# Hybrid layer: dilated attention, SSD scan, pooling, gated merge, embedding gate

A Trainium2 kernel in Tile, and a series of changes to it. Each change is traced through the code, then its result is given.

The kernel runs a list of `jobs`, each a hook or a matrix product whose weights arrive on `nc.sync` in `raw` tiles and are split by `A` and by `V` or `G` into F32R `hi` and `lo` parts, so that `product` lets `PE` accumulate three products per contraction tile. Every weight entry ends in `tick()`, which advances one generator from `tasks` and one from `other`; attention, the SSD scan, norms and operand splits are interleaved with the matmuls in this way, and `flush` runs them out where a job needs them complete. Intermediate data lives in [128, 512] tiles of tag "t", 2 KiB per partition each, with `NT` slots, while the normalised input fills two 32 KiB tiles of tag "H" that the merged result later takes over. PSUM is divided into three "s" and five "g" tiles of one bank each. Reads, writes and slot reuse are ordered by tracked dependencies, and a slot returns only after every accessor of its tile.

## The inputs

The reference program's inputs, by name, type and shape:

~~~text
x: float32 [1, 512, 2048]
p: float32 [1, 1, 512, 256]
norm_g: float32 [1, 2048]
w_in: float32 [1, 2048, 20512]
conv_w: float32 [1, 4, 3072]
conv_b: float32 [1, 3072]
dt_bias: float32 [1, 32]
a_log: float32 [1, 32]
d_skip: float32 [1, 32]
ssd_norm_g: float32 [1, 2048]
w_br_ssd: float32 [1, 2048, 2048]
pool_w: float32 [1, 4, 512, 512]
pool_scale: float32 [1, 2048]
w_br_pool: float32 [1, 2048, 2048]
q_norm_g: float32 [1, 128]
k_norm_g: float32 [1, 128]
w_br_attn: float32 [1, 512, 2048]
w_out: float32 [1, 2048, 2048]
ple_norm_g: float32 [1, 2048]
w_ple_gate: float32 [1, 2048, 2048]
w_ple_proj: float32 [1, 256, 2048]
~~~

## The kernel

This version passes the check below.

~~~python
from collections import deque
from contextlib import ExitStack
import concourse.bass as bass
import concourse.tile as tile
from concourse import mybir
from concourse.masks import make_identity
from concourse._compat import with_exitstack
F32 = mybir.dt.float32
F32R = mybir.dt.float32r
AF = mybir.ActivationFunctionType
ALU = mybir.AluOpType
AX = mybir.AxisListType
PSUM = bass.MemoryType.PSUM
DRAM = bass.MemoryType.DRAM
L = 512
D = 2048
NT = 54
EPS = 1e-6
NEG = -3e38
SCALE = 128.0 ** -0.5
Z_SSD, XBC, BM, CM, DT = 0, 2048, 4096, 4608, 5120
U_POOL, Z_POOL, QO, KO, VO, Z_ATT, GATES = 5152, 7200, 9248, 10784, 12320, 13856, 14368
WINDOWS = (2, 4, 8, 16)
DIL = (1, 4, 4)
@with_exitstack
def hybrid_kernel(ctx: ExitStack, tc: tile.TileContext, x, p, norm_g, w_in, conv_w, conv_b, dt_bias, a_log,
                  d_skip, ssd_norm_g, w_br_ssd, pool_w, pool_scale, w_br_pool, q_norm_g, k_norm_g, w_br_attn,
                  w_out, ple_norm_g, w_ple_gate, w_ple_proj, out):
    nc = tc.nc
    V, A, G, PE = nc.vector, nc.scalar, nc.gpsimd, nc.tensor
    x, out = x[0], out[0]
    p, w_in, conv_w = p[0, 0], w_in[0], conv_w[0]
    w_br_ssd, pool_w, w_br_pool, w_br_attn = w_br_ssd[0], pool_w[0], w_br_pool[0], w_br_attn[0]
    w_out, w_ple_gate, w_ple_proj = w_out[0], w_ple_gate[0], w_ple_proj[0]
    const = ctx.enter_context(tc.tile_pool(name="const", bufs=1))
    big = ctx.enter_context(tc.tile_pool(name="big", bufs=2))
    tp = ctx.enter_context(tc.tile_pool(name="tp", bufs=NT))
    wp = ctx.enter_context(tc.tile_pool(name="wp", bufs=3))
    psum = ctx.enter_context(tc.tile_pool(name="psum", bufs=3, space=PSUM))
    dram = ctx.enter_context(tc.tile_pool(name="dram", bufs=1, space=DRAM))
    ctx.enter_context(tc.manual_schedule())
    def T(name="t", dtype=F32):
        return tp.tile([128, L], dtype, name=name, tag="t")
    def PS():
        return psum.tile([128, L], F32, name="ps", tag="s", bufs=3)
    def PG():
        return psum.tile([128, L], F32, name="pg", tag="g", bufs=5)
    def rows(t):
        return slice(t * 128, (t + 1) * 128)
    tasks, other = deque(), deque()
    now = {"t": 0}
    def step(q):
        while q:
            try:
                next(q[0])
                return
            except StopIteration:
                q.popleft()
    def tick():
        now["t"] += 1
        step(tasks)
        step(other)
    def flush():
        while tasks or other:
            tick()
    def fresh(t0, n):
        while now["t"] < t0 + n:
            yield
    plan, raws, parts = [], {}, {}
    state = {"dma": 0, "split": 0}
    EARLY = 6
    def load(n):
        while state["dma"] <= n and state["dma"] < len(plan):
            src, k, c = plan[state["dma"]]
            t = wp.tile([128, k, c], F32, name="raw", tag="raw", bufs=2)
            nc.sync.dma_start(out=t, in_=src.rearrange("(k p) c -> p k c", p=128))
            raws[state["dma"]] = t
            state["dma"] += 1
    def split(n):
        while state["split"] <= n and state["split"] < len(plan):
            i = state["split"]
            load(i)
            r = raws.pop(i)
            _, k, c = plan[i]
            if c == 32:
                hl = wp.tile([128, k, 2 * c], F32R, name="hi", tag="hi")
                A.copy(hl[:, :, 0:c], r)
                V.tensor_sub(hl[:, :, c:], r, hl[:, :, 0:c].bitcast(F32))
                parts[i] = hl
            else:
                hi = wp.tile([128, k, c], F32R, name="hi", tag="hi")
                lo = wp.tile([128, k, c], F32R, name="lo", tag="lo")
                A.copy(hi, r)
                (G if 1 < i < EARLY else V).tensor_tensor(lo, r, hi.bitcast(F32), op=ALU.subtract)
                parts[i] = (hi, lo)
            state["split"] += 1
            load(i + 2)
    jobs = []
    def product(ps, lh, ll, rh, rl, first, last):
        PE.matmul(ps, lhsT=lh, rhs=rh, start=first, stop=False)
        PE.matmul(ps, lhsT=lh, rhs=rl, start=False, stop=False)
        PE.matmul(ps, lhsT=ll, rhs=rh, start=False, stop=last)
    def job_a(w, c0, kn, xk, evac, pre=None, post=None):
        es = []
        for e in range(kn // 2):
            plan.append((w[e * 256:(e + 1) * 256, c0:c0 + L], 2, L))
            es.append(len(plan) - 1)
        def run():
            ps = {}
            for e, idx in enumerate(es):
                split(idx + (1 if idx < 4 else 2))
                hi, lo = parts.pop(idx)
                for t in range(4):
                    if e == 0:
                        ps[t] = PG()
                    for k in range(2):
                        kt = 2 * e + k
                        xh, xl = xk(kt, t)
                        product(ps[t], xh, xl, hi[:, k], lo[:, k], kt == 0, kt == kn - 1)
                if e == len(es) - 1:
                    for t in range(4):
                        evac(t, ps[t])
                    if post:
                        post()
                tick()
        jobs.append((pre, run))
    def job_b(w, c0, kn, xk, evac, pre=None, post=None, tiles=2):
        es = []
        for e in range(kn // 4):
            plan.append((w[e * 512:(e + 1) * 512, c0:c0 + tiles * 128], 4, tiles * 128))
            es.append(len(plan) - 1)
        def run():
            ps = {}
            for e, idx in enumerate(es):
                split(idx + 2)
                hi, lo = parts.pop(idx)
                for n in range(tiles):
                    if e == 0:
                        ps[n] = PG()
                    for k in range(4):
                        kt = 4 * e + k
                        xh, xl = xk(kt)
                        product(ps[n], hi[:, k, rows(n)], lo[:, k, rows(n)], xh, xl, kt == 0, kt == kn - 1)
                if e == len(es) - 1:
                    for n in range(tiles):
                        evac(n, ps[n])
                    if post:
                        post()
                tick()
        jobs.append((pre, run))
    def hook(f):
        jobs.append((f, lambda: None))
    ident = const.tile([128, 128], F32, name="ident")
    make_identity(nc, ident)
    cols = const.tile([128, 188], F32, name="cols")
    SG, PSC, PLG, CB, QK, CW, DSK = 0, 16, 32, 48, 72, 76, 172
    small = const.tile([128, 160], F32, name="small")
    small_at = {"n": 0}
    def sm(n):
        a = small_at["n"]
        small_at["n"] += n
        assert small_at["n"] <= 160
        return small[:, a:a + n]
    ss16, rt16 = sm(16), sm(16)
    ss16b, rt16b = sm(16), sm(16)
    scr16, scr16b = sm(16), sm(16)
    def rsqrt(dst, src, tmp, inv_n):
        V.tensor_scalar(src, src, inv_n, EPS, op0=ALU.mult, op1=ALU.add)
        A.activation(tmp, src, AF.Sqrt)
        V.reciprocal(dst, tmp)
        V.tensor_mul(tmp, dst, dst)
        V.tensor_mul(tmp, tmp, src)
        V.tensor_scalar(tmp, tmp, -0.5, 1.5, op0=ALU.mult, op1=ALU.add)
        V.tensor_mul(dst, dst, tmp)
    def split_to(hi, lo, src):
        A.copy(hi, src)
        V.tensor_sub(lo, src, hi.bitcast(F32))
    def split_scaled(hi, lo, ps, col):
        A.activation(hi, ps, AF.Identity, scale=col)
        V.scalar_tensor_tensor(lo, ps, col, hi.bitcast(F32), op0=ALU.mult, op1=ALU.subtract)
    def row_bcast(ap1, n, off=0):
        return bass.AP(tensor=ap1.tensor, offset=ap1.offset + off, ap=[[0, 128], [1, n]])
    ple_d = dram.tile([L, D], F32, name="ple_d")
    pT = {}
    def load_p():
        pt = []
        for i in range(2):
            t = T("p")
            nc.sync.dma_start(out=t.rearrange("q (t c) -> q t c", t=2),
                              in_=p[i * 256:(i + 1) * 256, :].rearrange("(t q) c -> q t c", q=128))
            pt.append(t)
        return pt
    xt = [[T("x") for _ in range(4)] for _ in range(4)]
    def load_xt(t):
        for j in range(4):
            nc.sync.dma_start(out=xt[t][j], in_=x[rows(t), j * L:(j + 1) * L])
    def load_columns():
        va, vb = T("va"), T("vb")
        V.memset(va[0:80, 0:128], 0.0)
        for o, ap, n in ((SG, ssd_norm_g, 16), (PSC, pool_scale, 16), (PLG, ple_norm_g, 16), (CB, conv_b, 24),
                         (QK, q_norm_g, 1), (QK + 1, k_norm_g, 1)):
            G.dma_start(out=va[o:o + n, 0:128], in_=ap[0].rearrange("(r c) -> r c", c=128))
        G.dma_start(out=vb[0:96, 0:128], in_=conv_w.rearrange("k (r c) -> (k r) c", c=128))
        for i in range(2):
            G.dma_start(out=cols[64 * i:64 * i + 64, DSK:DSK + 16],
                        in_=bass.AP(tensor=d_skip.tensor, offset=d_skip.offset + i, ap=[[0, 64], [2, 16]]))
        yield
        yield
        ps = PS()
        PE.transpose(ps[:, 0:76], va[0:76, 0:128], ident[0:76, 0:76])
        PE.transpose(ps[:, 128:224], vb[0:96, 0:128], ident[0:96, 0:96])
        V.tensor_copy(cols[:, 0:76], ps[:, 0:76])
        V.tensor_copy(cols[:, CW:CW + 96], ps[:, 128:224])
        V.tensor_mul(cols[:, QK + 2:QK + 3], cols[:, QK:QK + 1], cols[:, QK + 1:QK + 2])
    def col(o):
        return cols[:, o:o + 1]
    Hh = big.tile([128, 16, L], F32R, name="hh", tag="H")
    Hl = big.tile([128, 16, L], F32R, name="hl", tag="H")
    HT = [Hh, Hl]
    gb = []
    def warm(n):
        ps = PG()
        for _ in range(n):
            PE.matmul(ps[:, 0:128], lhsT=ident, rhs=ident, start=True, stop=True)
    def start():
        grow = T("grow")
        nc.sync.dma_start(out=grow[0:4], in_=norm_g.rearrange("o (r c) -> (o r) c", c=L))
        pt = load_p()
        load(0)
        load_xt(0)
        load(1)
        load_xt(1)
        load_xt(2)
        A.activation(scr16[:, 0:1], ident[:, 0:1], AF.Sqrt)
        def g_rows(j):
            ps = PG()
            PE.matmul(ps, lhsT=ident[0:4, j:j + 1].to_broadcast([4, 128]), rhs=grow[0:4], start=True, stop=True)
            gb.append(T("gb"))
            A.copy(gb[j], ps)
        warm(4)
        for kt in range(2):
            ps = PS()
            for t in range(4):
                c = (t % 2) * 256 + kt * 128
                PE.transpose(ps[:, rows(t)], pt[t // 2][:, c:c + 128], ident)
            pT[kt] = T("ph", F32R), T("pl", F32R)
            split_to(*pT[kt], ps)
        split(0)
        g_rows(0)
        g_rows(1)
        for j in range(2, 4):
            gb.append(T("gb"))
            G.dma_start(out=gb[j], in_=row_bcast(norm_g, L, j * L))
        load_xt(3)
    def x_sq(t):
        for j in range(4):
            sq = T("sq")
            A.activation(sq, xt[t][j], AF.Square, accum_out=ss16[:, 4 * t + j:4 * t + j + 1])
    def x_scale(t):
        V.tensor_reduce(rt16b[:, t:t + 1], ss16[:, 4 * t:4 * t + 4], axis=AX.X, op=ALU.add)
        rsqrt(rt16[:, t:t + 1], rt16b[:, t:t + 1], scr16[:, t:t + 1], 1.0 / D)
        for j in range(4):
            if j >= 2:
                G.tensor_scalar(xt[t][j], xt[t][j], rt16[:, t:t + 1], 1.0, op0=ALU.mult, op1=ALU.mult)
                G.tensor_tensor(xt[t][j], xt[t][j], gb[j], op=ALU.mult)
            else:
                V.scalar_tensor_tensor(xt[t][j], xt[t][j], rt16[:, t:t + 1], gb[j], op0=ALU.mult, op1=ALU.mult)
    def x_turn(t):
        for j in range(4):
            ps = PS()
            for k in range(4):
                PE.transpose(ps[:, rows(k)], xt[t][j][:, rows(k)], ident)
            pv = ps.rearrange("q (k c) -> q k c", k=4)
            hv, lv = Hh[:, 4 * j:4 * j + 4, rows(t)], Hl[:, 4 * j:4 * j + 4, rows(t)]
            A.copy(hv, pv)
            V.tensor_sub(lv, pv, hv.bitcast(F32))
    def x_norm():
        split(2)
        x_scale(1)
        x_sq(2)
        yield
        x_turn(0)
        split(3)
        x_scale(2)
        x_sq(3)
        yield
        x_turn(1)
        split(4)
        x_scale(3)
        yield
        x_turn(2)
        x_turn(3)
    def hk(kt):
        return HT[0][:, kt], HT[1][:, kt]
    def hkt(kt, t):
        return HT[0][:, kt, rows(t)], HT[1][:, kt, rows(t)]
    def ple_evac(j):
        def f(t, ps):
            o = T("ple")
            if t % 4:
                V.tensor_copy(o, ps)
            else:
                A.copy(o, ps)
            nc.sync.dma_start(out=ple_d[rows(t), j * L:(j + 1) * L], in_=o)
        return f
    hook(start)
    hook(lambda: (x_sq(0), split(1), x_scale(0), x_sq(1)))
    hook(lambda: tasks.append(x_norm()))
    for j in range(4):
        job_a(w_ple_proj, j * L, 2, lambda kt, t: (pT[kt][0][:, rows(t)], pT[kt][1][:, rows(t)]), ple_evac(j))
    hook(flush)
    hook(lambda: tasks.append(load_columns()))
    qT, kT, vv, oo, stat = {}, {}, {}, {}, {}
    masks = {}
    def make_masks():
        m = T("mask")
        masks["t"] = m
        G.memset(m, 0.0)
        G.affine_select(out=m[:, 0:128], in_=m[:, 0:128], compare_op=ALU.is_ge, fill=NEG, base=0,
                        pattern=[[1, 128]], channel_multiplier=-1)
        G.affine_select(out=m[:, 128:256], in_=m[:, 128:256], compare_op=ALU.is_ge, fill=NEG, base=0,
                        pattern=[[-1, 128]], channel_multiplier=1)
        G.affine_select(out=m[:, 256:384], in_=m[:, 256:384], compare_op=ALU.is_ge, fill=NEG, base=0,
                        pattern=[[-1, 128]], channel_multiplier=1)
        v = m[:, 384:388]
        V.tensor_reduce(v, ident.rearrange("q (a c) -> q c a", c=4), axis=AX.X, op=ALU.max)
        V.tensor_scalar(v, v, -NEG, NEG, op0=ALU.mult, op1=ALU.add)
        mv = m[:, 256:384].rearrange("q (a c) -> q a c", c=4)
        V.tensor_tensor(mv, mv, v[:, None, :].to_broadcast([128, 32, 4]), op=ALU.min)
    def qk_evac(raw, ss):
        def f(t, ps):
            q, sq = T("q"), T("sq")
            A.copy(q, ps)
            G.tensor_tensor(sq, q, q, op=ALU.mult)
            V.tensor_reduce(ss[:, 4 * t:4 * t + 4], sq.rearrange("q (h d) -> q h d", h=4), axis=AX.X, op=ALU.add)
            raw[t] = q
        return f
    def qk_norm(gi, raw, ss, rt, tmp, dst, is_k):
        rsqrt(rt, ss, tmp, 1.0 / 128)
        for t in range(4):
            qv = raw[t].rearrange("q (h d) -> q h d", h=4)
            V.tensor_mul(qv, qv, rt[:, 4 * t:4 * t + 4][:, :, None].to_broadcast([128, 4, 128]))
        yield
        yield
        r = DIL[gi]
        for h in range(4):
            ps = PS()
            for t in range(4):
                PE.transpose(ps[:, rows(t)], raw[t][:, rows(h)], ident)
            o = T("kT" if is_k else "qT")
            ov, iv = o, ps
            if r > 1:
                ov = o.rearrange("q (r i) -> q i r", r=r)
                iv = ps.rearrange("q (i r) -> q i r", r=r)
            if is_k:
                A.activation(ov, iv, AF.Identity, scale=col(QK + 2))
            else:
                A.copy(ov, iv)
            dst[gi, h] = o
            if h % 2 == 1:
                yield
    def attn_core(gi, t0):
        yield from fresh(t0, 2)
        nm, den = stat[gi]
        r = DIL[gi]
        for h in range(4):
            oo[gi, h] = T("o")
        for b in range(4):
            wide = gi == 0 and b > 0
            kw = 256 if wide else 128
            nh = L // kw
            k0 = (b - 1) * 128 if wide else b * 128
            if gi == 2:
                mask = masks["t"][:, 256:384]
            elif wide:
                mask = masks["t"][:, 0:256]
            else:
                mask = masks["t"][:, 128:256]
            es = []
            mx = sm_mx[:, 0:4]
            for z in range(4 // nh):
                ps = PS()
                for hh in range(nh):
                    h = z * nh + hh
                    PE.matmul(ps[:, hh * kw:(hh + 1) * kw], lhsT=qT[gi, h][:, rows(b)],
                              rhs=kT[gi, h][:, k0:k0 + kw], start=True, stop=True)
                e = T("e")
                ev = e.rearrange("q (h k) -> q h k", h=nh)
                V.tensor_add(ev, ps.rearrange("q (h k) -> q h k", h=nh),
                             mask[:, None, :].to_broadcast([128, nh, kw]))
                V.tensor_reduce(mx[:, z * nh:(z + 1) * nh], ev, axis=AX.X, op=ALU.max)
                es.append(e)
            V.tensor_scalar(nm[:, 4 * b:4 * b + 4], mx, -SCALE, None, op0=ALU.mult)
            for z in range(4 // nh):
                for hh in range(nh):
                    c = 4 * b + z * nh + hh
                    ev = es[z][:, hh * kw:(hh + 1) * kw]
                    A.activation(ev, ev, AF.Exp, bias=nm[:, c:c + 1], scale=SCALE, accum_out=den[:, c:c + 1])
            yield
            ets = []
            for z in range(4 // nh):
                ps = PS()
                for i in range(4):
                    PE.transpose(ps[:, rows(i)], es[z][:, rows(i)], ident)
                et = T("et")
                if z == 0:
                    A.copy(et, ps)
                else:
                    V.tensor_copy(et, ps)
                ets.append(et)
            yield
            ps = PS()
            for h in range(4):
                z, hh = divmod(h, nh)
                nk = kw // 128
                for kb in range(nk):
                    PE.matmul(ps[:, rows(h)], lhsT=vv[gi, k0 // 128 + kb][:, rows(h)],
                              rhs=ets[z][:, rows(hh * nk + kb)], start=kb == 0, stop=kb == nk - 1)
            for h in range(4):
                if gi == 0:
                    ov, iv = oo[gi, h][:, rows(b)], ps[:, rows(h)]
                else:
                    ov, iv = oo[gi, h].rearrange("q (i r) -> q r i", r=4)[:, b], ps[:, rows(h)]
                if h % 2:
                    V.tensor_copy(ov, iv)
                else:
                    A.copy(ov, iv)
            yield
        if gi == 2:
            other.append(combine())
    sm_mx = sm(4)
    for gi in range(3):
        stat[gi] = (sm(16), sm(16)) if gi == 0 else None
    st_more = const.tile([128, 64], F32, name="st_more")
    stat[1] = (st_more[:, 0:16], st_more[:, 16:32])
    stat[2] = (st_more[:, 32:48], st_more[:, 48:64])
    hook(make_masks)
    def v_perm(gi):
        def f(kt, t):
            if gi == 0:
                return hkt(kt, t)
            return tuple(HT[i][:, kt].rearrange("q (i r) -> q r i", r=4)[:, t] for i in range(2))
        return f
    def v_evac(gi):
        def f(t, ps):
            v = T("v")
            if t % 2:
                V.tensor_copy(v, ps)
            else:
                A.copy(v, ps)
            vv[gi, t] = v
        return f
    def attention(gi):
        rq, rk = {}, {}
        job_a(w_in, QO + gi * L, 16, hkt, qk_evac(rq, ss16),
              post=lambda: tasks.append(qk_norm(gi, rq, ss16, rt16, scr16, qT, False)))
        job_a(w_in, KO + gi * L, 16, hkt, qk_evac(rk, ss16b),
              post=lambda: tasks.append(qk_norm(gi, rk, ss16b, rt16b, scr16b, kT, True)))
        job_a(w_in, VO + gi * L, 16, v_perm(gi), v_evac(gi), post=lambda: tasks.append(attn_core(gi, now["t"])))
    for gi in range(3):
        attention(gi)
    zs_att, Ya = {}, {}
    def za_evac(j):
        def f(n, ps):
            z = T("za")
            A.activation(z, ps, AF.Silu)
            zs_att[2 * j + n] = z
        return f
    w_d = dram.tile([12, L], F32, name="w_d")
    def combine():
        rw = {}
        for gi in range(3):
            r = DIL[gi]
            for s in range(2):
                ps = PS()
                for b in range(4):
                    PE.transpose(ps[0:4, rows(b)], stat[gi][s][:, 4 * b:4 * b + 4], ident)
                o = T("st")
                ov, iv = o[0:4], ps[0:4]
                if r > 1:
                    ov = ov.rearrange("q (i r) -> q r i", r=r)
                    iv = iv.rearrange("q (r i) -> q r i", r=r)
                A.copy(ov, iv)
                rw[gi, s] = o
            yield
        m = T("mn")
        V.tensor_tensor(m[0:4], rw[0, 0][0:4], rw[1, 0][0:4], op=ALU.min)
        V.tensor_tensor(m[0:4], m[0:4], rw[2, 0][0:4], op=ALU.min)
        for gi in range(3):
            V.tensor_sub(rw[gi, 0][0:4], m[0:4], rw[gi, 0][0:4])
            A.activation(rw[gi, 0][0:4], rw[gi, 0][0:4], AF.Exp)
            G.tensor_tensor(rw[gi, 1][0:4], rw[gi, 0][0:4], rw[gi, 1][0:4], op=ALU.mult)
        yield
        z = rw[0, 1]
        V.tensor_add(z[0:4], z[0:4], rw[1, 1][0:4])
        V.tensor_add(z[0:4], z[0:4], rw[2, 1][0:4])
        for i in range(4):
            V.reciprocal(z[0:4, rows(i)], z[0:4, rows(i)])
            yield
        for gi in range(3):
            V.tensor_mul(rw[gi, 0][0:4], rw[gi, 0][0:4], z[0:4])
            G.dma_start(out=w_d[4 * gi:4 * gi + 4, :], in_=rw[gi, 0][0:4])
        yield
        yield
        for h in range(4):
            for gi in range(3):
                wb = T("wb")
                nc.sync.dma_start(out=wb, in_=row_bcast(w_d, L, (4 * gi + h) * L))
                rw[gi, h, "b"] = wb
            yield
            for gi in range(3):
                (V if gi == 0 else G).tensor_tensor(oo[gi, h], oo[gi, h], rw[gi, h, "b"], op=ALU.mult)
            yield
            o = oo[0, h]
            V.tensor_add(o, o, oo[1, h])
            V.tensor_add(o, o, oo[2, h])
            V.tensor_mul(o, o, zs_att[h])
            Ya[h] = o
    for j in range(2):
        job_b(w_in, Z_ATT + j * 256, 16, hk, za_evac(j))
    conv = {}
    def conv_evac(ct0):
        def f(n, ps):
            ct = ct0 + n
            a = T("cv")
            A.activation(a, ps, AF.Identity, bias=col(CB + ct), scale=col(CW + 72 + ct))
            for s in range(1, 4):
                V.scalar_tensor_tensor(a[:, s:], ps[:, :L - s], col(CW + (3 - s) * 24 + ct), a[:, s:],
                                       op0=ALU.mult, op1=ALU.add)
            A.activation(a, a, AF.Silu)
            conv[ct] = a
        return f
    dts = {}
    acT_d = dram.tile([128, 128], F32, name="acT_d")
    eaT_d = dram.tile([128, 128], F32, name="eaT_d")
    def dt_prep():
        d0 = T("dt0")
        dts["bias"], dts["a"] = d0[:, 0:32], d0[:, 32:64]
        dts["d0"] = d0
        for o, ap in ((0, dt_bias), (32, a_log)):
            nc.sync.dma_start(out=d0[:, o:o + 32], in_=row_bcast(ap, 32))
        A.activation(dts["a"], dts["a"], AF.Exp)
        c = T("tri")
        dts["c"] = c
        G.memset(c, 1.0)
        G.affine_select(out=c[:, 0:128], in_=c[:, 0:128], compare_op=ALU.is_ge, fill=0.0, base=0,
                        pattern=[[1, 128]], channel_multiplier=-1)
        dts["tri"], dts["one"] = c[:, 0:128], c[:, 128:256]
    hook(dt_prep)
    def dt_evac(ps):
        o = T("dtf")
        A.copy(o[0:64], ps[0:64])
        other.append(dt_task(o))
    def dt_task(o):
        d1, d2 = T("dt1"), T("dt2")
        d0 = dts["d0"]
        dt, da, acum, ea = (d1[:, rows(i)] for i in range(4))
        dec, etot, t1, t2 = (d2[:, rows(i)] for i in range(4))
        t3, t4 = d0[:, rows(1)], d0[:, rows(2)]
        dts.update(dt=dt, acum=acum, ea=ea, dec=dec, etot=etot)
        yield
        yield
        ps = PS()
        for c in range(4):
            PE.transpose(ps[:, c * 64:c * 64 + 64], o[0:64, rows(c)], ident[0:64, 0:64])
        cv = lambda a: a.rearrange("q (c h) -> q c h", c=4)
        bc = lambda a: a[:, None, :].to_broadcast([128, 4, 32])
        pv = ps[:, 0:256].rearrange("q (c s h) -> q c s h", c=4, s=2)
        V.tensor_tensor(cv(t1), pv[:, :, 0], bc(dts["bias"]), op=ALU.add)
        V.tensor_tensor(cv(t1), pv[:, :, 1], cv(t1), op=ALU.add)
        V.scalar_tensor_tensor(t2, t1, -1.0, t1, op0=ALU.mult, op1=ALU.max)
        A.activation(t2, t2, AF.Exp, scale=-1.0)
        yield
        V.tensor_scalar(t3, t2, 2.0, None, op0=ALU.add)
        V.reciprocal(t4, t3)
        V.tensor_mul(t2, t2, t4)
        V.tensor_mul(t3, t2, t2)
        yield
        V.tensor_scalar(t4, t3, 1.0 / 17, None, op0=ALU.mult)
        for k in (15, 13, 11, 9, 7, 5, 3):
            V.scalar_tensor_tensor(t4, t4, 1.0 / k, t3, op0=ALU.add, op1=ALU.mult)
        yield
        V.scalar_tensor_tensor(t4, t4, 1.0, t2, op0=ALU.add, op1=ALU.mult)
        V.tensor_scalar(t1, t1, 0.0, None, op0=ALU.max)
        V.scalar_tensor_tensor(dt, t4, 2.0, t1, op0=ALU.mult, op1=ALU.add)
        V.scalar_tensor_tensor(cv(da), cv(dt), -1.0, bc(dts["a"]), op0=ALU.mult, op1=ALU.mult)
        yield
        yield
        ps = PS()
        PE.matmul(ps[:, 0:128], lhsT=dts["tri"], rhs=da, start=True, stop=True)
        PE.matmul(ps[:, 128:256], lhsT=dts["one"], rhs=da, start=True, stop=True)
        V.tensor_copy(acum, ps[:, 0:128])
        A.activation(ea, ps[:, 0:128], AF.Exp)
        A.activation(etot, ps[:, 128:256], AF.Exp)
        V.tensor_sub(dec, ps[:, 128:256], acum)
        A.activation(dec, dec, AF.Exp)
        yield
        yield
        ps = PS()
        PE.transpose(ps[:, 0:128], acum, ident)
        PE.transpose(ps[:, 128:256], ea, ident)
        V.tensor_copy(t1, ps[:, 0:128])
        V.tensor_copy(t2, ps[:, 128:256])
        G.dma_start(out=acT_d[:, :], in_=t1)
        G.dma_start(out=eaT_d[:, :], in_=t2)
    btok, cbm = {}, {}
    def ssd_prep(t0):
        yield from fresh(t0, 2)
        for j in range(4):
            bt, ct = conv[16 + j], conv[20 + j]
            ps = PS()
            for c in range(4):
                PE.transpose(ps[:, rows(c)], bt[:, rows(c)], ident)
            btok[j] = T("btok")
            A.copy(btok[j], ps)
            ps = PS()
            for c in range(4):
                PE.matmul(ps[:, rows(c)], lhsT=bt[:, rows(c)], rhs=ct[:, rows(c)], start=True, stop=True)
            cbm[j] = T("cbm")
            V.tensor_mul(cbm[j].rearrange("q (c l) -> q c l", c=4), ps.rearrange("q (c l) -> q c l", c=4),
                         dts["tri"][:, None, :].to_broadcast([128, 4, 128]))
            yield
    bcs, bc_at = {}, {"n": 0}
    def load_bc(n):
        while bc_at["n"] <= min(n, 15):
            j, c = divmod(bc_at["n"], 4)
            b = [T("bc"), T("bc")]
            r = c * 32 + 8 * j
            for i in range(2):
                nc.sync.dma_start(out=b[i], in_=row_bcast(acT_d, L, (r + 4 * i) * 128))
            if c > 0:
                e = T("eb")
                for i in range(2):
                    nc.sync.dma_start(out=e[64 * i:64 * i + 64].rearrange("q (r l) -> q r l", r=4),
                                      in_=bass.AP(tensor=eaT_d.tensor, offset=eaT_d.offset + (r + i) * 128,
                                                  ap=[[0, 64], [256, 4], [1, 128]]))
                b.append(e)
            bcs[bc_at["n"]] = b
            bc_at["n"] += 1
    def ssd_core(j, t0):
        S = None
        hv = lambda a: a.rearrange("q (h d) -> q h d", h=8)
        def hb(name, c):
            return dts[name][:, c * 32 + 8 * j:c * 32 + 8 * j + 8][:, :, None].to_broadcast([128, 8, 64])
        st = {}
        def front(c):
            load_bc(4 * j + c + 2)
            bc = bcs.pop(4 * j + c)
            ps = PS()
            for k in range(4):
                PE.transpose(ps[:, rows(k)], conv[4 * j + k][:, rows(c)], ident)
            xtok, xdt, xdec = T("xtok"), T("xdt"), None
            A.copy(xtok, ps)
            G.tensor_tensor(hv(xdt), hv(xtok), hb("dt", c), op=ALU.mult)
            if c < 3:
                xdec = T("xdec")
                G.tensor_tensor(hv(xdec), hv(xdt), hb("dec", c), op=ALU.mult)
            for i in range(2):
                for h in range(4):
                    n = c * 32 + 8 * j + 4 * i + h
                    V.tensor_scalar(bc[i][:, rows(h)], bc[i][:, rows(h)], dts["acum"][:, n:n + 1], 0.0,
                                    op0=ALU.subtract, op1=ALU.min)
                A.activation(bc[i], bc[i], AF.Exp)
            st[c] = (bc, xdt, xdec)
        load_bc(4 * j)
        yield from fresh(t0, 2)
        front(0)
        yield
        for c in range(4):
            if c < 3:
                front(c + 1)
                yield
            bc, xdt, xdec = st.pop(c)
            for i in range(2):
                bv = bc[i].rearrange("q (h l) -> q h l", h=4)
                V.tensor_mul(bv, bv, cbm[j][:, rows(c)][:, None, :].to_broadcast([128, 4, 128]))
            if c > 0:
                po = PS()
                for k in range(4):
                    PE.matmul(po[:, rows(k)], lhsT=S[:, rows(k)], rhs=conv[20 + j][:, rows(c)],
                              start=True, stop=True)
                y = bc[2]
                V.tensor_mul(y, po, y)
            if c < 3:
                pst = PS()
                PE.matmul(pst, lhsT=btok[j][:, rows(c)], rhs=xdec, start=True, stop=True)
                if c == 0:
                    S = T("S")
                    V.tensor_copy(S, pst)
                else:
                    V.tensor_mul(hv(S), hv(S), hb("etot", c))
                    V.tensor_add(S, S, pst)
            yield
            pd = PS()
            for h in range(8):
                q = slice(64 * (h % 2), 64 * (h % 2) + 64)
                PE.matmul(pd[q, rows(h // 2)], lhsT=xdt[:, h * 64:h * 64 + 64], rhs=bc[h // 4][:, rows(h % 4)],
                          start=True, stop=True)
            if c > 0:
                V.tensor_add(y, y, pd)
            else:
                y = pd
            for k in range(4):
                o = conv[4 * j + k][:, rows(c)]
                V.scalar_tensor_tensor(o, o, col(DSK + 4 * j + k), y[:, rows(k)], op0=ALU.mult, op1=ALU.add)
            ssd_done[j] = c
            yield
    ssd_done = {}
    dt_job_entry = len(plan)
    plan.append((w_in[:, DT:DT + 32], 16, 32))
    def dt_run():
        split(dt_job_entry + 2)
        hl = parts.pop(dt_job_entry)
        ps = PG()
        for kt in range(16):
            xh, xl = hk(kt)
            PE.matmul(ps[0:64], lhsT=hl[:, kt], rhs=xh, start=kt == 0, stop=False)
            PE.matmul(ps[0:64], lhsT=hl[:, kt], rhs=xl, start=False, stop=kt == 15)
        dt_evac(ps)
        tick()
    jobs.append((None, dt_run))
    for ct in range(16, 24, 2):
        job_b(w_in, XBC + ct * 128, 16, hk, conv_evac(ct),
              post=(lambda: tasks.append(ssd_prep(now["t"]))) if ct == 22 else None)
    for j in range(4):
        for i in range(2):
            ct = 4 * j + 2 * i
            job_b(w_in, XBC + ct * 128, 16, hk, conv_evac(ct),
                  post=(lambda j=j: tasks.append(ssd_core(j, now["t"]))) if i else None)
    Y, Yh, Yl, sq_sum = conv, {}, {}, {}
    def z_evac(kt0):
        def f(n, ps):
            kt = kt0 + n
            assert ssd_done[kt // 4] == 3
            z = T("zs")
            A.activation(z, ps, AF.Silu)
            y = Y[kt]
            V.tensor_mul(y, y, z)
            A.activation(z, y, AF.Square)
            if kt == 0:
                sq_sum["t"] = z
            else:
                G.tensor_tensor(sq_sum["t"], sq_sum["t"], z, op=ALU.add)
        return f
    for kt in range(0, 16, 2):
        job_b(w_in, Z_SSD + kt * 128, 16, hk, z_evac(kt))
    def y_norm():
        yield
        s, r, v = sq_sum["t"], T("r"), T("v")
        ps = PS()
        PE.matmul(ps, lhsT=dts["one"], rhs=s, start=True, stop=True)
        V.tensor_scalar(v, ps, 1.0 / D, EPS, op0=ALU.mult, op1=ALU.add)
        A.activation(s, v, AF.Sqrt)
        for i in range(4):
            V.reciprocal(r[:, rows(i)], s[:, rows(i)])
        V.tensor_mul(s, r, r)
        V.tensor_mul(s, s, v)
        V.tensor_scalar(s, s, -0.5, 1.5, op0=ALU.mult, op1=ALU.add)
        V.tensor_mul(r, r, s)
        yield
        for k0 in range(0, 16, 3):
            ks = range(k0, min(k0 + 3, 16))
            for kt in ks:
                V.scalar_tensor_tensor(Y[kt], Y[kt], col(SG + kt), r, op0=ALU.mult, op1=ALU.mult)
            for kt in ks:
                Yh[kt], Yl[kt] = T("yh", F32R), T("yl", F32R)
                A.copy(Yh[kt], Y[kt])
                (V if kt % 3 == 0 else G).tensor_tensor(Yl[kt], Y[kt], Yh[kt].bitcast(F32), op=ALU.subtract)
            yield
    hook(lambda: tasks.append(y_norm()))
    m, gs, done = {}, {}, {i: 0 for i in range(16)}
    def gate_job(br, f):
        def ev(n, ps):
            g = T("g")
            A.activation(g, ps, AF.Sigmoid)
            gs[2 * f + n] = g
        job_b(w_in, GATES + br * D + f * 256, 16, hk, ev)
    def br_job(w, kn, xk, f, first, pre=None):
        def ev(n, ps):
            i = 2 * f + n
            done[i] += 1
            g = gs.pop(i)
            V.tensor_mul(g, g, ps)
            if first:
                m[i] = g
            else:
                G.tensor_tensor(m[i], m[i], g, op=ALU.add)
        job_b(w, f * 256, kn, xk, ev, pre=pre)
    def merge(br, w, kn, xk, first, pre=None, after_gates=None):
        gate_job(br, 0)
        for f in range(8):
            if f < 7:
                gate_job(br, f + 1)
            if f == 6 and after_gates:
                hook(after_gates)
            br_job(w, kn, xk, f, first, pre=pre if f == 0 else None)
    merge(0, w_br_ssd, 16, lambda kt: (Yh[kt], Yl[kt]), True, pre=flush)
    Yah = {}
    def ya_split():
        for h in range(4):
            a, b = T("yah", F32R), T("yal", F32R)
            split_to(a, b, Ya[h])
            Yah[h] = (a, b)
            yield
    hook(lambda: tasks.append(ya_split()))
    merge(2, w_br_attn, 4, lambda kt: Yah[kt], False, pre=flush)
    inv = const.tile([128, 16], F32, name="inv")
    def make_inv():
        for t in range(16):
            G.memset(inv[:, t:t + 1], 1.0 / (t + 1))
    hook(make_inv)
    Yp, Yph = {}, {}
    def pool_group(g):
        w = WINDOWS[g]
        u, zp, pl = {}, {}, {}
        def u_evac(i):
            def f(n, ps):
                u[2 * i + n] = T("u")
                A.copy(u[2 * i + n], ps)
            return f
        def pooled():
            for k in range(4):
                s = u[k]
                d = 1
                while d < w:
                    s2 = T("s")
                    V.tensor_copy(s2[:, 0:d], s[:, 0:d])
                    V.tensor_add(s2[:, d:], s[:, d:], s[:, :L - d])
                    s = s2
                    d *= 2
                q = T("q")
                V.scalar_tensor_tensor(q, s, 1.0 / w, u[k], op0=ALU.mult, op1=ALU.subtract)
                V.tensor_mul(s[:, 0:w - 1], s[:, 0:w - 1], inv[:, 0:w - 1])
                V.tensor_sub(q[:, 0:w - 1], s[:, 0:w - 1], u[k][:, 0:w - 1])
                a, b = T("plh", F32R), T("pll", F32R)
                split_to(a, b, q)
                pl[k] = (a, b)
                yield
        def zp_evac(i):
            def f(n, ps):
                zp[2 * i + n] = T("zp")
                A.activation(zp[2 * i + n], ps, AF.Silu)
            return f
        def lin_evac(i):
            def f(n, ps):
                k = 2 * i + n
                kt = 4 * g + k
                V.scalar_tensor_tensor(zp[k], ps, col(PSC + kt), zp[k], op0=ALU.mult, op1=ALU.mult)
                Yp[kt] = zp[k]
            return f
        for i in range(2):
            job_b(w_in, U_POOL + g * L + i * 256, 16, hk, u_evac(i),
                  post=(lambda: tasks.append(pooled())) if i else None)
        for i in range(2):
            job_b(w_in, Z_POOL + g * L + i * 256, 16, hk, zp_evac(i))
        for i in range(2):
            job_b(pool_w[g], i * 256, 4, lambda kt: pl[kt], lin_evac(i), pre=flush)
    for g in range(4):
        pool_group(g)
    def yp_split():
        for kt in range(16):
            a, b = T("yph", F32R), T("ypl", F32R)
            split_to(a, b, Yp[kt])
            Yph[kt] = (a, b)
            if kt % 2:
                yield
    hook(lambda: tasks.append(yp_split()))
    MT = {}
    def m_split():
        for i in range(16):
            assert done[i] == 3
            split_to(MT["h"][:, i], MT["l"][:, i], m[i])
            if i % 2:
                yield
    def after_gates():
        MT["h"] = big.tile([128, 16, L], F32R, name="mh", tag="H")
        MT["l"] = big.tile([128, 16, L], F32R, name="ml", tag="H")
        tasks.append(m_split())
    merge(1, w_br_pool, 16, lambda kt: Yph[kt], False, pre=flush, after_gates=after_gates)
    hook(flush)
    xn, Xh, Xl = {}, {}, {}
    def load_x(j):
        for t in range(4):
            xn[t, j] = T("xn")
            nc.sync.dma_start(out=xn[t, j], in_=x[rows(t), j * L:(j + 1) * L])
    def wo_evac(j):
        def f(t, ps):
            V.tensor_add(xn[t, j], xn[t, j], ps)
            sq = T("sq")
            A.activation(sq, xn[t, j], AF.Square, accum_out=ss16[:, 4 * t + j:4 * t + j + 1])
        return f
    def xn_task(j):
        yield
        for k in range(4):
            kt = 4 * j + k
            ps = PS()
            for t in range(4):
                PE.transpose(ps[:, rows(t)], xn[t, j][:, rows(k)], ident)
            Xh[kt], Xl[kt] = T("xh", F32R), T("xl", F32R)
            split_scaled(Xh[kt], Xl[kt], ps, col(PLG + kt))
            if k == 1:
                yield
        if j == 3:
            V.tensor_reduce(rt16b[:, 0:4], ss16.rearrange("q (t j) -> q t j", t=4), axis=AX.X, op=ALU.add)
            rsqrt(rt16[:, 0:4], rt16b[:, 0:4], scr16[:, 0:4], 1.0 / D)
    for j in range(4):
        job_a(w_out, j * L, 16, lambda kt, t: (MT["h"][:, kt, rows(t)], MT["l"][:, kt, rows(t)]), wo_evac(j),
              pre=lambda j=j: load_x(j), post=lambda j=j: tasks.append(xn_task(j)))
    ple = {}
    def load_ple(j):
        for t in range(4):
            ple[t] = T("ple")
            nc.sync.dma_start(out=ple[t], in_=ple_d[rows(t), j * L:(j + 1) * L])
    def gate_evac(j):
        def f(t, ps):
            s = T("sg")
            n = 2 if j == 3 and t == 3 else 1
            w = L // n
            for i in range(n):
                c = slice(i * w, (i + 1) * w)
                A.activation(s[:, c], ps[:, c], AF.Sigmoid, scale=rt16[:, t:t + 1])
                V.tensor_mul(s[:, c], s[:, c], ple[t][:, c])
                V.tensor_add(xn[t, j][:, c], xn[t, j][:, c], s[:, c])
                eng = nc.sync if j == 3 else G
                eng.dma_start(out=out[rows(t), j * L + i * w:j * L + (i + 1) * w], in_=xn[t, j][:, c])
        return f
    for j in range(4):
        job_a(w_ple_gate, j * L, 16, lambda kt, t: (Xh[kt][:, rows(t)], Xl[kt][:, rows(t)]), gate_evac(j),
              pre=(lambda j=j: load_ple(j)))
    for pre, run in jobs:
        if pre:
            pre()
        run()
    flush()
_INS = ['x', 'p', 'norm_g', 'w_in', 'conv_w', 'conv_b', 'dt_bias', 'a_log', 'd_skip', 'ssd_norm_g', 'w_br_ssd',
        'pool_w', 'pool_scale', 'w_br_pool', 'q_norm_g', 'k_norm_g', 'w_br_attn', 'w_out', 'ple_norm_g',
        'w_ple_gate', 'w_ple_proj']
_OUTS = [((1, 512, 2048), 'float32')]
def kernel(**inputs):
    import numpy as _np
    import concourse.bacc as _bacc
    import concourse.tile as _tile
    from concourse import mybir as _mybir
    from concourse.bass_utils import run_bass_kernel_spmd as _run
    nc = _bacc.Bacc("TRN2", target_bir_lowering=False, num_devices=1)
    arrays, args = {}, []
    for name in _INS:
        a = _np.ascontiguousarray(inputs[name])
        arrays[f"in_{name}_dram"] = a
        args.append(nc.dram_tensor(f"in_{name}_dram", a.shape, _mybir.dt.from_np(a.dtype), kind="ExternalInput").ap())
    for i, (shape, dtype) in enumerate(_OUTS):
        dt = _mybir.dt.from_np(_np.dtype(dtype))
        args.append(nc.dram_tensor(f"out_{i}_dram", shape, dt, kind="ExternalOutput").ap())
    with _tile.TileContext(nc) as tc:
        hybrid_kernel(tc, *args)
    r = _run(nc, [arrays], core_ids=[0])
    got = tuple(r.results[0][f"out_{i}_dram"] for i in range(len(_OUTS)))
    return got[0]
~~~

## The check

Each version is built for the chip and then run in the instruction-level simulator with its race detector on. The run must end, and the outputs must be finite and agree with the reference within bounds. A version can fail by a data race (a PSUM bank conflict among them), a semaphore race, a deadlock, NaN or inf, wrong values, a read of memory that it has not written, or a refusal by the build. The simulator fills memory that was never written with NaN and refuses most reads of bytes that still belong to an earlier tile. Tile gives a tile its slot at its first write; tiles of one tag take their slots in the order in which the code first writes them, while other ready work may be reordered; a deadlock over slots is found when the kernel is built.

## Change 1, to the kernel above

~~~diff
--- before.py
+++ after.py
@@ -14,7 +14,7 @@
 DRAM = bass.MemoryType.DRAM
 L = 512
 D = 2048
-NT = 54
+NT = 52
 EPS = 1e-6
 NEG = -3e38
 SCALE = 128.0 ** -0.5
@@ -72,7 +72,7 @@
     def load(n):
         while state["dma"] <= n and state["dma"] < len(plan):
             src, k, c = plan[state["dma"]]
-            t = wp.tile([128, k, c], F32, name="raw", tag="raw", bufs=2)
+            t = wp.tile([128, k, c], F32, name="raw", tag="raw", bufs=3)
             nc.sync.dma_start(out=t, in_=src.rearrange("(k p) c -> p k c", p=128))
             raws[state["dma"]] = t
             state["dma"] += 1
@@ -94,7 +94,7 @@
                 (G if 1 < i < EARLY else V).tensor_tensor(lo, r, hi.bitcast(F32), op=ALU.subtract)
                 parts[i] = (hi, lo)
             state["split"] += 1
-            load(i + 2)
+            load(i + 3)
     jobs = []
     def product(ps, lh, ll, rh, rl, first, last):
         PE.matmul(ps, lhsT=lh, rhs=rh, start=first, stop=False)
@@ -267,7 +267,7 @@
                 V.scalar_tensor_tensor(xt[t][j], xt[t][j], rt16[:, t:t + 1], gb[j], op0=ALU.mult, op1=ALU.mult)
     def x_turn(t):
         for j in range(4):
-            ps = PS()
+            ps = PG() if j == 3 else PS()
             for k in range(4):
                 PE.transpose(ps[:, rows(k)], xt[t][j][:, rows(k)], ident)
             pv = ps.rearrange("q (k c) -> q k c", k=4)
@@ -862,7 +862,7 @@
             a, b = T("yph", F32R), T("ypl", F32R)
             split_to(a, b, Yp[kt])
             Yph[kt] = (a, b)
-            if kt % 2:
+            if kt % 3 == 2:
                 yield
     hook(lambda: tasks.append(yp_split()))
     MT = {}
@@ -913,16 +913,17 @@
             nc.sync.dma_start(out=ple[t], in_=ple_d[rows(t), j * L:(j + 1) * L])
     def gate_evac(j):
         def f(t, ps):
-            s = T("sg")
+            last = j == 3 and t in (1, 3)
             n = 2 if j == 3 and t == 3 else 1
             w = L // n
+            s = T("sg") if last else ps
+            eng = G if j == 3 and t == 1 else V
             for i in range(n):
                 c = slice(i * w, (i + 1) * w)
                 A.activation(s[:, c], ps[:, c], AF.Sigmoid, scale=rt16[:, t:t + 1])
-                V.tensor_mul(s[:, c], s[:, c], ple[t][:, c])
-                V.tensor_add(xn[t, j][:, c], xn[t, j][:, c], s[:, c])
-                eng = nc.sync if j == 3 else G
-                eng.dma_start(out=out[rows(t), j * L + i * w:j * L + (i + 1) * w], in_=xn[t, j][:, c])
+                eng.tensor_tensor(ple[t][:, c], s[:, c], ple[t][:, c], op=ALU.mult)
+                eng.tensor_tensor(xn[t, j][:, c], xn[t, j][:, c], ple[t][:, c], op=ALU.add)
+                (nc.sync if j == 3 else G).dma_start(out=out[rows(t), j * L + i * w:j * L + (i + 1) * w], in_=xn[t, j][:, c])
         return f
     for j in range(4):
         job_a(w_ple_gate, j * L, 16, lambda kt, t: (Xh[kt][:, rows(t)], Xl[kt][:, rows(t)]), gate_evac(j),
~~~

The change sets `NT` to 52, deepens `raw` to three buffers with `load(i + 3)`, moves one `x_turn` tile to `PG()`, yields in `yp_split` every third tile, and reworks `gate_evac` around `ps` and `ple`. Two things are to be checked: whether at most 52 tiles of tag "t" are ever live together, and whether every operand `gate_evac` hands to `G` lies in SBUF.

Three points fill tag "t". In the first merge, 32 `Yh`/`Yl`, 4 `Ya` and 16 gate tiles make 52. In the last merge `yp_split` turns each `Yp` into two tiles. With `if kt % 3 == 2:` it ends on its sixth step, after `gate_job` 0 wrote two gates on four entries and before `gate_job` 1 writes its two. Tile 15 sees 16 `m` + 2 gates + 30 split + 1 `Yp` + 2 new = 51; the next gates give 16 + 32 + 4 = 52. In the final product 32 `Xh`/`Xl`, 16 `xn` and 4 `ple` make 52, and `sg` is written only at `j == 3`, when 12 `xn` tiles have left. 52 slots hold. With three `raw` buffers of 4 KiB the pools come to 104 + 64 + 36 KiB and about 2 KiB of `const`, under the usable 208, and entry i + 3 can take the slot of entry i, whose readers stand just before `load(i + 3)`.

`eng` is `G` only for `j == 3 and t == 1`. There `last` is true, so `s = T("sg")` is SBUF, as are `ple[t]` and `xn[t, j]`. In `gate_evac`, only `A` touches `ps` for that tile. Where `s` is `ps`, both steps run on `V`, which can read PSUM, and the stores on `G` read `xn`. No PSUM operand reaches `G`.

Verdict: it passes the check.

Result: the version passed the check.

## Change 2, on top of change 1

~~~diff
--- before.py
+++ after.py
@@ -267,7 +267,7 @@
                 V.scalar_tensor_tensor(xt[t][j], xt[t][j], rt16[:, t:t + 1], gb[j], op0=ALU.mult, op1=ALU.mult)
     def x_turn(t):
         for j in range(4):
-            ps = PG() if j == 3 else PS()
+            ps = PS()
             for k in range(4):
                 PE.transpose(ps[:, rows(k)], xt[t][j][:, rows(k)], ident)
             pv = ps.rearrange("q (k c) -> q k c", k=4)
@@ -913,17 +913,15 @@
             nc.sync.dma_start(out=ple[t], in_=ple_d[rows(t), j * L:(j + 1) * L])
     def gate_evac(j):
         def f(t, ps):
-            last = j == 3 and t in (1, 3)
             n = 2 if j == 3 and t == 3 else 1
             w = L // n
-            s = T("sg") if last else ps
-            eng = G if j == 3 and t == 1 else V
             for i in range(n):
                 c = slice(i * w, (i + 1) * w)
-                A.activation(s[:, c], ps[:, c], AF.Sigmoid, scale=rt16[:, t:t + 1])
-                eng.tensor_tensor(ple[t][:, c], s[:, c], ple[t][:, c], op=ALU.mult)
-                eng.tensor_tensor(xn[t, j][:, c], xn[t, j][:, c], ple[t][:, c], op=ALU.add)
-                (nc.sync if j == 3 else G).dma_start(out=out[rows(t), j * L + i * w:j * L + (i + 1) * w], in_=xn[t, j][:, c])
+                A.activation(ps[:, c], ps[:, c], AF.Sigmoid, scale=rt16[:, t:t + 1])
+                V.tensor_mul(ple[t][:, c], ps[:, c], ple[t][:, c])
+                V.tensor_add(xn[t, j][:, c], xn[t, j][:, c], ple[t][:, c])
+                eng = nc.sync if j == 3 else G
+                eng.dma_start(out=out[rows(t), j * L + i * w:j * L + (i + 1) * w], in_=xn[t, j][:, c])
         return f
     for j in range(4):
         job_a(w_ple_gate, j * L, 16, lambda kt, t: (Xh[kt][:, rows(t)], Xl[kt][:, rows(t)]), gate_evac(j),
~~~

The change returns every `x_turn` tile to `PS()` and makes `gate_evac` apply the sigmoid in place in `ps` for all tiles, with both elementwise steps on `V`. Two things are to be checked: whether each `ps` slot stays held until `V.tensor_mul` has read the sigmoid, and whether `Xh`, `Xl`, `xn` and `ple` together fit the 52 slots of tag "t".

`job_a` takes four `PG()` tiles per job from the five slots of tag "g". For each t the order in the code is the last matmul of `product`, `A.activation(ps[:, c], ps[:, c], AF.Sigmoid, scale=rt16[:, t:t + 1])`, then `V.tensor_mul(ple[t][:, c], ps[:, c], ple[t][:, c])`, the last access to `ps`. A slot's release depends on all accessors, so the next job's matmul cannot enter it before that multiply has read. The multiply needs nothing from the next job, so the wait ends. `V.tensor_add` reads only `ple[t]` and `xn[t, j]`.

During the first gate job, `xn_task(3)` writes its last four pairs in the first two ticks, which gives 16 `Xh` and 16 `Xl`. `load_x` has made 16 `xn` tiles and `load_ple(0)` makes 4: 32 + 16 + 4 = 52. The sigmoid stays in PSUM and the product goes into `ple[t]`, so no further "t" tile is written. Before `load_ple(1)`, the code has read the four old `ple` tiles and stored four `xn` tiles; the next count is 32 + 12 + 4 = 48. The 52 slots suffice.

Verdict: it passes the check.

Result: the version passed the check.

## Change 3, on top of change 1

~~~diff
--- before.py
+++ after.py
@@ -14,7 +14,7 @@
 DRAM = bass.MemoryType.DRAM
 L = 512
 D = 2048
-NT = 52
+NT = 54
 EPS = 1e-6
 NEG = -3e38
 SCALE = 128.0 ** -0.5
@@ -267,7 +267,7 @@
                 V.scalar_tensor_tensor(xt[t][j], xt[t][j], rt16[:, t:t + 1], gb[j], op0=ALU.mult, op1=ALU.mult)
     def x_turn(t):
         for j in range(4):
-            ps = PG() if j == 3 else PS()
+            ps = PS()
             for k in range(4):
                 PE.transpose(ps[:, rows(k)], xt[t][j][:, rows(k)], ident)
             pv = ps.rearrange("q (k c) -> q k c", k=4)
~~~

The change raises `NT` from 52 to 54, keeping three `raw` buffers, and takes every `x_turn` tile from `PS()`. Two things are to be checked: whether `const`, `big`, `tp` and `wp` together fit the usable SBUF of a partition, and whether three "s" buffers suffice for `x_turn`, each being evacuated into `Hh` and `Hl` before its reuse.

Each "t" tile is 512 F32 values, 2 KiB per partition, so `tp` with 54 slots needs 108 KiB. `big` keeps two tiles of 16 × 512 × 4 bytes, 64 KiB. In `wp` the largest `raw`, `hi` and `lo` tiles are 4 KiB each, and each tag has three slots: 36 KiB. `const` holds 128 + 188 + 160 + 64 + 16 = 556 F32 columns, 2224 bytes before padding.

The Trainium skill's page "SBUF — State Buffer" gives 224 KiB of active memory per partition, of which about 208 KiB is left beside the DMA descriptor scratch. `tp`, `big` and `wp` alone come to 108 + 64 + 36 = 208 KiB, so nothing remains for `const`. With `const`, `big` and `tp` placed, under 34 KiB is free, and `wp` asks for 36.

For `x_turn`, each `ps` is read by `A.copy(hv, pv)` and `V.tensor_sub(lv, pv, hv.bitcast(F32))`, which stand in the code before the next `PS()` is written, so three slots rotate properly. That place holds, but `wp` cannot be allocated and the build stops.

Verdict: the build refuses it.

Result: the version was refused by the build.

~~~text
ValueError: Not enough space for pool "wp" with 36 kb per partition, max_allocated=0 in MemoryType.SB. There was 33.65625 kb per partition left
  Pool allocated at kernel.py:38
  line 956, in kernel: hybrid_kernel(tc, *args)
~~~

## Change 4, to the kernel above

~~~diff
--- before.py
+++ after.py
@@ -94,7 +94,7 @@
                 (G if 1 < i < EARLY else V).tensor_tensor(lo, r, hi.bitcast(F32), op=ALU.subtract)
                 parts[i] = (hi, lo)
             state["split"] += 1
-            load(i + 2)
+            load(i + 3)
     jobs = []
     def product(ps, lh, ll, rh, rl, first, last):
         PE.matmul(ps, lhsT=lh, rhs=rh, start=first, stop=False)
@@ -862,7 +862,7 @@
             a, b = T("yph", F32R), T("ypl", F32R)
             split_to(a, b, Yp[kt])
             Yph[kt] = (a, b)
-            if kt % 2:
+            if kt % 3 == 2:
                 yield
     hook(lambda: tasks.append(yp_split()))
     MT = {}
~~~

The change makes `split` call `load(i + 3)` in place of `load(i + 2)`, with `raw` still at two buffers, and lets `yp_split` yield after every third tile. Two things are to be checked: whether each `raw` tile finds a slot whose earlier tile's readers come before its load in the code, and whether all of `Yph` is written before the first `br_job` reads it.

`raw` has two slots, and `start` fills them with `load(0)` and `load(1)`. `split(0)` reads entry 0 with `A.copy(hi, r)` and the subtraction on `V`, then calls `load(3)`, whose loop writes entries 2 and 3. Entry 2 takes the slot of entry 0. Entry 3 finds both slots held by entries 1 and 2, whose readers stand later, in `split(1)` and `split(2)`.

The DMA of entry 3 waits on `nc.sync`, and the DMAs of `load_xt(3)` stand behind it. The `xt[3]` tiles are first writes of tag "t" that precede the `sq` tiles of `x_sq(0)`, so `A.activation(sq, ...)` cannot take its slot yet. The kernel runs under `tc.manual_schedule()`, so ScalarE's instructions keep the order in which the code writes them, and the `A.copy` of `split(1)` stays behind `x_sq(0)`. Entry 3 waits for `split(1)`, that for `x_sq(0)`, that for `load_xt(3)`, and that for entry 3.

`Yph` is safe, since `pre=flush` exhausts `yp_split` before the first `br_job`, but the circle closes in `start`.

Verdict: it deadlocks.

Result: the version deadlocked.

~~~text
DeadlockException: Deadlock detected!
Tile raw_157 (needed by I-158, InstDMACopy from kernel.py::76) is waiting for a slot of tag 'raw' (without tag= or offset=, a tile's tag is its name) of pool 'wp' (bufs=2); all of that tag's slots are held by raw_117, raw_155.
If the tiles on a line above must be live at the same time, raise bufs= for their tag or give some of them another tag.
  line 954, in kernel: with _tile.TileContext(nc) as tc:
~~~

## Change 5, on top of change 1

~~~diff
--- before.py
+++ after.py
@@ -921,9 +921,10 @@
             for i in range(n):
                 c = slice(i * w, (i + 1) * w)
                 A.activation(s[:, c], ps[:, c], AF.Sigmoid, scale=rt16[:, t:t + 1])
-                eng.tensor_tensor(ple[t][:, c], s[:, c], ple[t][:, c], op=ALU.mult)
-                eng.tensor_tensor(xn[t, j][:, c], xn[t, j][:, c], ple[t][:, c], op=ALU.add)
-                (nc.sync if j == 3 else G).dma_start(out=out[rows(t), j * L + i * w:j * L + (i + 1) * w], in_=xn[t, j][:, c])
+                V.tensor_mul(s[:, c], s[:, c], ple[t][:, c])
+                V.tensor_add(xn[t, j][:, c], xn[t, j][:, c], s[:, c])
+                eng = nc.sync if j == 3 else G
+                eng.dma_start(out=out[rows(t), j * L + i * w:j * L + (i + 1) * w], in_=xn[t, j][:, c])
         return f
     for j in range(4):
         job_a(w_ple_gate, j * L, 16, lambda kt, t: (Xh[kt][:, rows(t)], Xl[kt][:, rows(t)]), gate_evac(j),
~~~

The change makes `gate_evac` multiply the sigmoid by `ple[t]` in place in `s`, add `s` into `xn`, and issue both steps on `V` for every tile. Two things are to be checked: whether `V` may write the product back into `s` where `s` is `ps`, and whether each `ps` slot stays held until the add into `xn` has read it.

`s` is `ps` for every tile except t = 1 and t = 3 of `j == 3`, where it is `T("sg")`. `V.tensor_mul(s[:, c], s[:, c], ple[t][:, c])` then has one PSUM input, one SBUF input and an F32 output in PSUM, each element written where it was read. The Trainium skill's page "PSUM — Partial Sum Buffer" allows VectorE to write 4-byte types there and to take one tensor input from PSUM. `V.tensor_add` likewise reads `s` from PSUM and `xn[t, j]` from SBUF. Both instructions are legal.

A job takes four of the five "g" slots. Per tile, the last matmul, `A.activation`, `tensor_mul` and `tensor_add` follow one another, each reading what the one before wrote. Release depends on every accessor, so the slot stays held through the add. The next job's matmul into it comes later in the code and, for the slot, waits only on these earlier instructions.

Tag "t" holds 32 `Xh`/`Xl` + 16 `xn` + 4 `ple` = 52 at `j == 0`; `sg` appears after 12 `xn` have gone. In `gate_evac`, `G` receives only stores from `xn`.

Verdict: it passes the check.

Result: the version passed the check.

## Change 6, on top of change 2

~~~diff
--- before.py
+++ after.py
@@ -862,7 +862,7 @@
             a, b = T("yph", F32R), T("ypl", F32R)
             split_to(a, b, Yp[kt])
             Yph[kt] = (a, b)
-            if kt % 3 == 2:
+            if kt % 2:
                 yield
     hook(lambda: tasks.append(yp_split()))
     MT = {}
@@ -913,6 +913,7 @@
             nc.sync.dma_start(out=ple[t], in_=ple_d[rows(t), j * L:(j + 1) * L])
     def gate_evac(j):
         def f(t, ps):
+            s = T("sg")
             n = 2 if j == 3 and t == 3 else 1
             w = L // n
             for i in range(n):
~~~

The change lets `yp_split` yield after every second tile and adds an `s = T("sg")` call to `gate_evac`, whose body does not use `s`. Two things are to be checked: whether the live "t" tiles stay within 52 as `yp_split` overlaps the evacuations of the first gate jobs, and whether a tile that is never written takes no slot.

With `if kt % 2:` `yp_split` takes eight steps of two tiles, one per tick of `gate_job` 0 and `gate_job` 1, which have four entries each. Each job writes its two gates before its fourth tick, so step eight meets four gates. Before tile 14 tag "t" holds 16 `m` + 4 gates + 28 split + 2 `Yp` = 50. Tile 14 adds two and frees one: 51. The `yph` of tile 15 makes 52, and its `ypl` needs a 53rd slot.

The holders are 16 `m`, 4 gates, 16 `yph`, 15 `ypl` and `Yp[15]`. `Yp[15]` is still read by the very `V.tensor_sub(lo, src, hi.bitcast(F32))` that waits. The gates leave after `br_job`, whose every sum includes the `ypl` of tile 15. The other split tiles feed all eight `br_job` calls, and `m` is read until `m_split`. `tc.manual_schedule()` keeps `V` in the written order, so later weight subtractions stall behind the wait, and the three `raw` slots fill too. Nothing can release.

The unused `s = T("sg")` is never written and takes no slot, so it plays no part.

Verdict: it deadlocks.

Result: the version deadlocked.

~~~text
DeadlockException: Deadlock detected!
Tile raw_13828 (needed by I-13829, InstDMACopy from kernel.py::76) is waiting for a slot of tag 'raw' (without tag= or offset=, a tile's tag is its name) of pool 'wp' (bufs=3); all of that tag's slots are held by raw_13710, raw_13748, raw_13786.
[cut]
~~~

## Change 7, to the kernel above

~~~diff
--- before.py
+++ after.py
@@ -14,7 +14,7 @@
 DRAM = bass.MemoryType.DRAM
 L = 512
 D = 2048
-NT = 54
+NT = 50
 EPS = 1e-6
 NEG = -3e38
 SCALE = 128.0 ** -0.5
@@ -72,7 +72,7 @@
     def load(n):
         while state["dma"] <= n and state["dma"] < len(plan):
             src, k, c = plan[state["dma"]]
-            t = wp.tile([128, k, c], F32, name="raw", tag="raw", bufs=2)
+            t = wp.tile([128, k, c], F32, name="raw", tag="raw", bufs=4)
             nc.sync.dma_start(out=t, in_=src.rearrange("(k p) c -> p k c", p=128))
             raws[state["dma"]] = t
             state["dma"] += 1
@@ -94,7 +94,7 @@
                 (G if 1 < i < EARLY else V).tensor_tensor(lo, r, hi.bitcast(F32), op=ALU.subtract)
                 parts[i] = (hi, lo)
             state["split"] += 1
-            load(i + 2)
+            load(i + 4)
     jobs = []
     def product(ps, lh, ll, rh, rl, first, last):
         PE.matmul(ps, lhsT=lh, rhs=rh, start=first, stop=False)
~~~

The change lowers `NT` from 54 to 50, gives `raw` four buffers, and makes `split` load four entries ahead. Two things are to be checked: whether the tiles of tag "t" live together in the `merge` phases, with `m`, `gs` and the split operands, never exceed 50, and whether each `raw` tile's slot is free when `load(i + 4)` writes it.

In the first merge `first` is true, so `m[i] = g` keeps every gate tile. `Yh` and `Yl` hold 32 slots of tag "t", and `Ya` holds 4 until `ya_split`. Before the gates of `gate_job(br, 7)` are written, `br_job` 0 to 5 have left 12 `m` tiles and `gate_job(br, 6)` two gates: 32 + 4 + 14 = 50. `A.activation(g, ps, AF.Sigmoid)` then needs a 51st slot.

No holder can leave. `Yh` and `Yl` are read again by `br_job` 6 and 7, `Ya` after the merge, and the gate tiles until `m_split`. When `A` stops, weights are split only two entries past the current one, half of `br_job` 6. The next `A.copy(hi, r)` stands behind the waiting activation, and `tc.manual_schedule()` keeps `A` in the written order. Without it `br_job` 6 cannot finish, `br_job` 7 cannot start, and `Yh` and `Yl` stay.

For `raw`, `split(i)` leaves entries i + 1 to i + 4 in four slots, and entry i is read before `load(i + 4)`. The rotation is right, but those four entries wait for the stalled copies, so the next load stops too and the circle is closed.

Verdict: it deadlocks.

Result: the version deadlocked.

~~~text
DeadlockException: Deadlock detected!
Tile g_9394 (needed by I-9395, InstActivation from kernel.py::775) is waiting for a slot of tag 't' of pool 'tp' (bufs=50); all of that tag's slots are held by g_7703, g_7705, g_7889, g_7891, g_8144, g_8146, g_8394, g_8396, g_8644, g_8646, g_8894, g_8896, g_9144, g_9146, o_1491, o_1492, o_1493, o_1494, yh_7661, yh_7665, yh_7669, yh_7710, yh_7714, yh_7718, yh_7757, yh_7761, yh_7765, yh_7802, yh_7806, yh_7810, yh_7847, yh_7851, yh_7855, yh_7894, yl_7662, yl_7666, yl_7670, yl_7711, yl_7715, yl_7719, yl_7758, yl_7762, yl_7766, yl_7803, yl_7807, yl_7811, yl_7848, yl_7852, yl_7856, yl_7895.
[cut]
~~~

## Change 8, to the kernel above

~~~diff
--- before.py
+++ after.py
@@ -918,9 +918,9 @@
             w = L // n
             for i in range(n):
                 c = slice(i * w, (i + 1) * w)
-                A.activation(s[:, c], ps[:, c], AF.Sigmoid, scale=rt16[:, t:t + 1])
-                V.tensor_mul(s[:, c], s[:, c], ple[t][:, c])
-                V.tensor_add(xn[t, j][:, c], xn[t, j][:, c], s[:, c])
+                A.activation(ps[:, c], ps[:, c], AF.Sigmoid, scale=rt16[:, t:t + 1])
+                V.tensor_mul(ple[t][:, c], ps[:, c], ple[t][:, c])
+                V.tensor_add(xn[t, j][:, c], xn[t, j][:, c], ple[t][:, c])
                 eng = nc.sync if j == 3 else G
                 eng.dma_start(out=out[rows(t), j * L + i * w:j * L + (i + 1) * w], in_=xn[t, j][:, c])
         return f
~~~

The change makes `gate_evac` write the sigmoid in place in `ps` and the product into `ple[t]`, leaving the `s = T("sg")` call with its tile unused. Two things are to be checked: whether a tile that is never written is accepted and takes no slot, and whether each `ps` and `ple[t]` slot stays held until its last reader on `V` has finished.

`s = T("sg")` still makes a tile object, but no line of `gate_evac` writes or reads `s` any more. A tile receives its slot at its first write, so this one never enters the count of tag "t". At `j == 0` that tag holds 16 `Xh`, 16 `Xl`, 16 `xn` and 4 `ple` tiles, 52 of 54. At each later `j`, four more `xn` tiles have been stored and released.

`ps` is written by the matmuls, then in place by `A.activation`, an F32 write that ScalarE may make to PSUM, and is last read by `V.tensor_mul(ple[t][:, c], ps[:, c], ple[t][:, c])`. That instruction has a single PSUM input. A release depends on all accessors, so the "g" slot stays held until the multiply has finished; the next job's matmul into it stands later in the code.

`ple[t]` is written by `load_ple`, overwritten by the multiply and last read by `V.tensor_add`. `load_ple(j + 1)` runs after all four evacuations of j, with new tiles, so each old slot is held through its add.

Verdict: it passes the check.

Result: the version passed the check.
